# A change to a kernel

A Trainium2 kernel in Tile. Each change is traced through the code before it is run; then its result is given, and at the end why.

## The inputs

From the reference program:

~~~python
D_MODEL = 2048
BATCH = 1
SEQ = 256
DEPTH = 1
HEAD_DIM = 128
H_A = 4
H_B = 6
H_C = 6
N_HEADS = H_A + H_B + H_C
H_SOFT = H_B + H_C
MIX_WIDTH = N_HEADS * HEAD_DIM
N_BRANCH = 3
D_FF = -(-(8 * D_MODEL) // (3 * 256)) * 256
Q_BLOCK = 128
MOBA_BLOCK = 256
MOBA_TOPK = 3
MOBA_Q_CHUNK = 32
DILATIONS = ((128, 1), (512, 4), (2048, 16))
BAND_BLOCK = 128
N_BUCKETS = 32
MAX_DISTANCE = 2048
RMS_EPS = 1e-6
NEG_INF = -1e30
kernel_name = 'hybrid_sb_moba_dilated_block'
_drawn_inputs = setup_inputs
def setup_inputs(seed: int = 0) -> dict:
    key = jax.random.key(seed)
    ks = jax.random.split(key, 11)
    def nrm(k, shape, s):
        return jax.random.normal(k, shape, jnp.float32) * s
    return {
        'x': nrm(ks[0], (BATCH, SEQ, D_MODEL), 1.0),
        'g_mix': 1.0 + nrm(ks[1], (DEPTH, D_MODEL), 0.02),
        'w_in': nrm(ks[2], (DEPTH, D_MODEL, 3 * MIX_WIDTH + N_BRANCH * D_MODEL), D_MODEL ** -0.5),
        'q_gain': 1.0 + nrm(ks[3], (DEPTH, H_SOFT, HEAD_DIM), 0.02),
        'k_gain': 1.0 + nrm(ks[4], (DEPTH, H_SOFT, HEAD_DIM), 0.02),
        'w_branch': nrm(ks[5], (DEPTH, MIX_WIDTH, D_MODEL), (MIX_WIDTH / N_BRANCH) ** -0.5),
        'w_out': nrm(ks[6], (DEPTH, D_MODEL, D_MODEL), D_MODEL ** -0.5),
        'g_ffn': 1.0 + nrm(ks[7], (DEPTH, D_MODEL), 0.02),
        'w_gu': nrm(ks[8], (DEPTH, D_MODEL, 2 * D_FF), D_MODEL ** -0.5),
        'w_down': nrm(ks[9], (DEPTH, D_FF, D_MODEL), D_FF ** -0.5),
        'rel_bias': nrm(ks[10], (N_BUCKETS, H_SOFT), 0.5),
    }
def setup_inputs(seed=0):
    import zlib
    import numpy as np
    out = dict(_drawn_inputs(seed))
    spreads = {}
    factors = {'g_mix': 5.4, 'q_gain': 8.0, 'k_gain': 8.0, 'g_ffn': 4.011}
    for name, (base, spread) in spreads.items():
        noise = np.random.default_rng([zlib.crc32(name.encode()), seed]).standard_normal(out[name].shape)
        drawn = base * np.exp(spread * noise) if base else spread * noise
        out[name] = __import__('jax').numpy.asarray(drawn.astype(out[name].dtype))
    for name, factor in factors.items():
        out[name] = (out[name] * factor).astype(out[name].dtype)
    return out
~~~

## The kernel

This version passes the check below. Parts that the changes do not touch are left out, as marked.

~~~python
from contextlib import ExitStack, nullcontext
import numpy as np
import concourse.bass as bass
import concourse.tile as tile
from concourse import mybir
from concourse._compat import with_exitstack
F32 = mybir.dt.float32
F32R = mybir.dt.float32r
U16 = mybir.dt.uint16
AF = mybir.ActivationFunctionType
ALU = mybir.AluOpType
AX = mybir.AxisListType
PSUM = bass.MemoryType.PSUM
DRAM = bass.MemoryType.DRAM
P = 128
D = 2048
S = 256
NT = S // P
KT = D // P
HD = 128
H_A, H_B, H_C = 4, 6, 6
NH = H_A + H_B + H_C
H_SOFT = H_B + H_C
D_FF = 5632
NF = D_FF // P
NB = 512
EPS = 1e-6
SCALE = HD ** -0.5
N_BUCKETS = 32
MAX_DISTANCE = 2048
NEG = -1e30
NDIST = 3 * P - 1
def distance_tables():
# ... lines 34 to 44 left out
    extra = np.concatenate([np.tile(causal, (H_B, 1)), np.tile(dilated, (H_C, 1))])
    return onehot, extra.astype(np.float32)
@with_exitstack
def hybrid_block(ctx: ExitStack, tc: tile.TileContext, x, w_in, w_branch, w_out, w_gu, w_down, rel_bias,
# ... lines 49 to 51 left out
    consts = ctx.enter_context(tc.tile_pool(name="consts", bufs=1))
    small = ctx.enter_context(tc.tile_pool(name="small", bufs=2))
    acc = ctx.enter_context(tc.tile_pool(name="acc", bufs=2, space=PSUM))
    tr = ctx.enter_context(tc.tile_pool(name="tr", bufs=2, space=PSUM))
    pat = ExitStack()
    att = pat.enter_context(tc.tile_pool(name="att", bufs=1, space=PSUM))
    dram = ctx.enter_context(tc.tile_pool(name="dram", bufs=1, space=DRAM))
    consts.tile([P, 276], F32, name="fill")
    fac = consts.tile([P, P], F32, name="fac")
    nc.scalar.dma_start(fac, factors)
    g1, g2 = fac[:, 0:KT], fac[:, KT:2 * KT]
    q_gain, k_gain = (fac[:, 2 * KT + i * H_SOFT:2 * KT + (i + 1) * H_SOFT] for i in range(2))
    ident = consts.tile([P, P], F32, name="ident")
    nc.gpsimd.memset(ident, 0.0)
    tc.keep_in_program_order(nc.gpsimd.affine_select(out=ident, in_=ident, compare_op=ALU.not_equal, fill=1.0, base=0,
                                                     pattern=[[-1, P]], channel_multiplier=1))
    def pool(stack, name, side, bufs=1):
        return stack.enter_context(tc.tile_pool(name=name, bufs=bufs, side=side, reuse_waits="tile"))
    h2_stack, ph1, pm, pgx = ExitStack(), ExitStack(), ExitStack(), ExitStack()
    LINE = 512
    pool(ctx, "rim", "right").tile([P, (LINE - 32) // 4], F32, name="rim")
    wpool = pool(ctx, "wpool", "right", 5)
    scratch = pool(ctx, "scratch", "right", 12)
    gx = pool(pgx, "gx", "right", 2)
    def half_kb(dt=F32):
        return scratch.tile([P, NB], dt, name="sc")
    turn = ["ps", "qs"]
    def banks():
        turn.reverse()
        return [acc.tile([P, NB], F32, name=turn[1]) for _ in range(2)]
    def fetch(dst, src):
        tc.keep_in_program_order(nc.sync.dma_start(dst, src))
    def split(hi, lo, src, pin=False):
        cast, rest = nc.scalar.copy(hi, src), nc.vector.tensor_sub(lo, src, hi.bitcast(F32))
        if pin:
            tc.keep_in_program_order(cast)
            tc.keep_in_program_order(rest)
        return cast, rest
    def block(w, k, col0):
        return w[col0 // NB, k // 2]
    def raw_weights(w, row0, c, col0):
        raw = wpool.tile([P, 2, NB], F32, name="w_raw", bufs=4)
        return raw, nc.sync.dma_start(raw, block(w, row0 // P + c, col0))
    def weights(w, row0, k0, nk, col0, there=()):
        for i, c in enumerate(range(k0, nk, 2)):
            raw = there[i] if i < len(there) else raw_weights(w, row0, c, col0)[0]
            hi = wpool.tile([P, 2, NB], F32R, name="w_hi")
            lo = wpool.tile([P, 2, NB], F32R, name="w_lo")
            split(hi, lo, raw)
            for k in range(2):
                yield c + k, hi[:, k, :], lo[:, k, :]
    stages, slow_stages = [], []
    def advance(queue):
        while queue:
            try:
                next(queue[0])
                return
            except StopIteration:
                queue.pop(0)
    def finish_stages(queue):
        while queue:
            advance(queue)
    def project(acts, k0, w, row0, nk, col0, ps=None, done=0, there=(), last=1):
        ps = ps or banks()
        held = []
        for k, w_hi, w_lo in weights(w, row0, done, nk, col0, there):
            if k:
                advance(stages)
            if k % 2 == 0 and k:
                advance(slow_stages)
            held.append((k, w_hi, w_lo))
            if k < nk - last or k == nk - 1:
                for t in range(NT):
                    for kk, hi, lo in held:
                        product(ps[t], *acts.plain(t, k0 + kk), hi, lo, kk == 0, kk == nk - 1)
                held = []
        return ps
    def woven(w):
        return w.rearrange("p (a b) -> p b a", a=2)
    def product(ps, ah, al, wh, wl, start=False, stop=False):
        how = dict(skip_group_check=True)
        wh, wl = woven(wh), woven(wl)
        nc.tensor.matmul(ps, ah, wh, start=start, stop=False, **how)
        nc.tensor.matmul(ps, ah, wl, start=False, stop=False, **how)
        nc.tensor.matmul(ps, al, wh, start=False, stop=stop, **how)
    def rsqrt_mean(dst, ss, n, cols):
        for _ in rsqrt_parts(dst, ss, n, cols):
            pass
    def rsqrt_parts(dst, ss, n, cols, after=nullcontext, done=None):
        v = small.tile([P, cols], F32, name=f"rs_v{cols}")
        nc.vector.tensor_scalar(v, ss, 1.0 / n, EPS, op0=ALU.mult, op1=ALU.add)
        y = small.tile([P, cols], F32, name=f"rs_y{cols}")
# ... lines 144 to 148 left out
        if done is not None:
            done.append(last)
        yield
        t = small.tile([P, cols], F32, name=f"rs_t{cols}")
# ... lines 153 to 158 left out
    def transpose4(src):
        pt = tr.tile([P, 4, P], F32, name="tr")
        for i in range(4):
            nc.tensor.transpose(pt[:, i, :], src[:, i * P:(i + 1) * P], ident)
        return pt
    class Columns:
        def __init__(self, pl, name, nk):
            self.hi, self.lo = (pl.tile([P, nk, S], F32R, name=f"{name}_{n}") for n in ("hi", "lo"))
        def put(self, c, t, src):
            k, q = slice(4 * c, 4 * c + 4), slice(t * P, (t + 1) * P)
            split(self.hi[:, k, q], self.lo[:, k, q], src)
        def plain(self, t, k):
            return self.hi[:, k, t * P:(t + 1) * P], self.lo[:, k, t * P:(t + 1) * P]
    def sums(t0, t1, pin=False):
        a11, a12, a21, a22 = (a[:, 2 * kh:2 * kh + 2, :] for a in (t0, t1) for kh in range(2))
        first = nc.vector.tensor_sub(a22, a21, a22)
        if pin:
            tc.keep_in_program_order(first)
        nc.vector.tensor_sub(a21, a11, a21)
        nc.vector.tensor_sub(a11, a22, a11)
        nc.vector.tensor_add(a12, a12, a11)
    SUM_AT = {3: (1, 0), 5: (1, 1), 6: (0, 0), 7: (0, 1)}
    class Sums:
        def __init__(self, pl, name, wc, alloc=True):
            self.wc, self.name, self.s = wc, name, {}
            if alloc:
                for c in wc:
                    self.place(pl, c)
        def place(self, pl, c):
            self.s[c] = [pl.tile([P, 4, S], F32R, name=f"{self.name}_s{n}{c}") for n in ("hi", "lo")]
        def put_sums(self, c, t0, t1, whole=None):
            sums(t0, t1)
            if whole is not None:
                split(*self.s[c], whole)
            else:
                for t, a in enumerate((t0, t1)):
                    split(*[x[:, :, t * P:(t + 1) * P] for x in self.s[c]], a)
        def form(self, f, c, j):
            if f in SUM_AT:
                kh, t = SUM_AT[f]
                return [x[:, 2 * kh + j, t * P:(t + 1) * P] for x in self.s[c]]
            return self.plain(*{1: (0, 4 * c + j), 2: (0, 4 * c + 2 + j), 4: (1, 4 * c + 2 + j)}[f])
    class Chunks(Sums):
        def __init__(self, pl, name, n, wc, alloc=True):
            super().__init__(pl, name, wc, False)
            self.t = {}
            if alloc:
                for c in range(n):
                    self.place(pl, c)
        def place(self, pl, c):
            if c in self.wc:
                super().place(pl, c)
                self.t[c] = [[pl.tile(sh, F32R, name=f"{self.name}_{t}{n}{c}") for n in ("hi", "lo")]
                             for t, sh in enumerate(([P, 4, P], [P, 2, P]))]
            else:
                self.t[c] = [pl.tile([P, 4, S], F32R, name=f"{self.name}_{n}{c}") for n in ("hi", "lo")]
        def put(self, c, t, src):
            if c in self.wc:
                split(*self.t[c][t], src[:, 2:4] if t else src)
            else:
                split(*[x[:, :, t * P:(t + 1) * P] for x in self.t[c]], src)
        def plain(self, t, k):
            c, i = k // 4, k % 4
            if c in self.wc:
                return [x[:, i - 2 if t else i] for x in self.t[c][t]]
            return [x[:, i, t * P:(t + 1) * P] for x in self.t[c]]
    class Both(Sums):
        def __init__(self, pl, cols, wc):
            super().__init__(pl, "b", wc)
            self.plain = cols.plain
    WC = (0, 1)
    def load(w, k, col0, pl=None):
        raw = pl.tile([P, 2, NB], F32, name="g_raw", bufs=6 if pl is gx else 4) if pl else wpool.tile([P, 2, NB], F32, name="w_raw", bufs=4)
        (nc.sync.dma_start if w is w_down else fetch)(raw, block(w, k, col0))
        return raw
    def parts(src):
        hi = wpool.tile([P, 2, NB], F32R, name="w_hi")
        lo = wpool.tile([P, 2, NB], F32R, name="w_lo")
        with tc.issue_after(fence.pop().ins) if fence else nullcontext():
            split_last[:] = split(hi, lo, src)
        advance(stages)
        split_count[0] += 1
        if split_count[0] % 2:
            advance(slow_stages)
        return hi, lo
    split_count = [0]
    doubled = []
    split_last, fence = [], []
    def snapshot(ps):
        sb = half_kb()
        nc.scalar.copy(sb, ps)
        return sb
    def add_into(dsts, srcs):
        for d, a in zip(dsts, srcs):
            tc.keep_in_program_order(nc.vector.tensor_add(d, d, a))
    def quarter(acts, w, kh, col0):
        return [load(w, 4 * c + 2 * kh, col0, gx) for c in acts.wc]
    def begin_pair(acts, w, colA, colB):
        b11, b12 = (quarter(acts, w, 0, col0) for col0 in (colA, colB))
        p11 = [parts(b) for b in b11]
        u = [gx.tile([P, 2, NB], F32, name="u") for _ in acts.wc]
        for a, b, d in zip(b11, b12, u):
            nc.vector.tensor_add(d, a, b)
        b21 = quarter(acts, w, 1, colA)
        return p11, b12, u, b21, [parts(b) for b in (u if w is w_gu else b21)]
    def project_pair(acts, w, colA, colB, begun=None, nxt=None, by_dma=False):
        cols = (colA, colB)
        X, Y = banks()
        Z, V = others()
        def form(ps, f, srcs, start, stop, split=False):
            for i, c in enumerate(acts.wc):
                wh, wl = srcs[i] if split else parts(srcs[i])
                for j in range(2):
                    product(ps, *acts.form(f, c, j), wh[:, j], wl[:, j], start and i + j == 0,
                            stop and i + j == len(acts.wc))
        def rest(n, k, p0, p1, start=False, stop=False, raw=None):
            wh, wl = parts(raw or load(w, k, cols[n]))
            for t, ps in ((1, p1), (0, p0)):
                for j in range(2):
                    product(ps, *acts.plain(t, k + j), wh[:, j], wl[:, j], bool(start and t == 1 and j == 0), stop and j == 1)
        ks = [k for c in range(KT // 4) if c not in acts.wc for k in (4 * c, 4 * c + 2)]
        p11, b12, u, b21, second = begun or begin_pair(acts, w, colA, colB)
        form(X, 1, p11, True, True, True)
        if w is w_gu:
            tc.keep_in_program_order(nc.scalar.copy(Y, X))
            form(Z, 5, second, True, True, True)
            doubled[:] = [tc.keep_in_program_order(nc.scalar.copy(V, Z))]
            form(Y, 2, b21, False, False)
        else:
            s1 = snapshot(X)
            form(Y, 2, second, True, False, True)
            form(Z, 5, u, True, True)
            z5 = snapshot(Z)
        plain = [load(w, k, colB) for k in ks[:2]]
        b22 = quarter(acts, w, 1, colB)
        if by_dma:
            for d, a in zip(b12, b22):
                nc.gpsimd.dma_start(d, a, accum_op=ALU.add)
        rest(1, ks[0], Z, V, start=w is not w_gu, raw=plain[0])
        rest(1, ks[1], Z, V, raw=plain[1])
        add_into(u, b22)
        form(X, 6, u, False, True)
        for d, a in zip(u, b21):
            nc.gpsimd.dma_start(d, a, accum_op=ALU.add)
        x2 = snapshot(X)
        rest(1, ks[2], Z, V)
# ... lines 305 to 308 left out
        rest(1, ks[3], Z, V, stop=True)
        c22 = half_kb()
        if w is w_gu:
            nc.vector.tensor_sub(c22, V, x3)
# ... lines 313 to 315 left out
        form(Z, 3, b22, False, True)
        c12 = half_kb()
        nc.vector.tensor_sub(c12, Z, x2)
        for k in ks[:2]:
# ... lines 320 to 324 left out
        if w is w_gu:
            return (Y, X, c12, c22), ahead
        c11 = half_kb()
        nc.vector.tensor_add(c11, Y, s1)
        return (c11, X, c12, c22), ahead
    def idle(n):
        nothing = tr.tile([P, NB], F32, name="tr")
        for _ in range(n):
            tc.keep_in_program_order(nc.tensor.matmul(nothing.rearrange("p (n q) -> p n q", q=P), zeros,
                                                      zeros[:, None, :].to_broadcast([P, NB // P, P]),
                                                      start=True, stop=True))
    x1 = dram.tile([NT, P, D], F32, name="x1")
    p1 = pool(ph1, "p1", "left")
    o_raw = p1.tile([P, NH, S], F32, name="o_raw")
    h = Columns(p1, "h", KT)
    hs = Both(p1, h, WC)
    pa = pool(pat, "pa", "left", 2)
    zeros = half_kb(F32R)[:, :P]
    nc.vector.memset(zeros.bitcast(F32), 0.0)
    def load_x(c, queue):
        xc = [half_kb() for _ in range(NT)]
        for t in range(NT):
            queue(xc[t], x[t * P:(t + 1) * P, c * NB:(c + 1) * NB])
        return xc
    def to_h(acts, src, c, t, g, by_scalar=False):
        pt = transpose4(src)
        tmp = half_kb().rearrange("p (k q) -> p k q", k=4)
        if by_scalar:
            for i in range(4):
                nc.scalar.activation(tmp[:, i], pt[:, i], AF.Copy, scale=g[:, 4 * c + i:4 * c + i + 1])
        else:
            nc.vector.tensor_mul(tmp, pt, g[:, 4 * c:4 * c + 4, None].to_broadcast([P, 4, P]))
        acts.put(c, t, tmp)
        return tmp
    def squares(xc, dst, c, pin=False):
        for t in range(NT):
            sq = nc.scalar.activation(half_kb(), xc[t], AF.Square, accum_out=dst[:, t, c:c + 1])
            if pin:
                tc.keep_in_program_order(sq)
    ss1 = small.tile([P, NT, 2], F32, name="ss1", bufs=1)
    rstd = small.tile([P, NT], F32, name="rstd", bufs=1)
    gq = consts.tile([P, H_SOFT], F32, name="gq")
# ... lines 367 to 369 left out
    for c in range(2, 4):
        whole[c] = gx.tile([P, NT, 4, P], F32, name="g_raw", bufs=6)
    columns = {c: [whole[c][:, t] for t in range(NT)] for c in range(4)}
    raws = [wpool.tile([P, 2, NB], F32, name="w_raw", bufs=4) for _ in range(2)]
# ... lines 374 to 382 left out
    for k in (4, 6):
        raw, issue = raw_weights(w_in, 0, k, V0)
        tc.keep_in_program_order(issue)
        there.append(raw)
    for c in range(2, 4):
        fetch(whole[c], across[c])
    def next_columns(c, t):
        col, g = columns[c][t], g1[:, 4 * c:4 * c + 4]
        if c == 3:
            for i in range(4):
                nc.scalar.activation(col[:, i], col[:, i], AF.Copy, scale=g[:, i:i + 1])
        else:
            nc.vector.tensor_mul(col, col, g[:, :, None].to_broadcast([P, 4, P]))
        h.put(c, t, col)
    def first_columns(t, n, w):
        k = slice(n, n + w)
        c = columns[0][t][:, k]
        nc.vector.tensor_mul(c, c, g1[:, k, None].to_broadcast([P, w, P]))
        nc.scalar.copy(h.hi[:, k, t * P:(t + 1) * P], c)
    def low_part(t, n):
        q, k = slice(t * P, (t + 1) * P), slice(n, n + 2)
        nc.vector.tensor_sub(h.lo[:, k, q], columns[0][t][:, k], h.hi[:, k, q].bitcast(F32))
    ps0 = banks()
    his, los = ([wpool.tile([P, 2, NB], F32R, name=f"w_{n}") for _ in range(2)] for n in ("hi", "lo"))
    W_HI, W_LO = ([t[k // 2][:, k % 2] for k in range(4)] for t in (his, los))
    RAW = [raws[k // 2][:, k % 2] for k in range(4)]
    how = dict(skip_group_check=True, stop=False)
    def high(k):
        nc.scalar.copy(W_HI[k], RAW[k])
    def low(k):
        nc.vector.tensor_sub(W_LO[k], RAW[k], W_HI[k].bitcast(F32))
    def high_high(t, k):
        nc.tensor.matmul(ps0[t], h.plain(t, k)[0], woven(W_HI[k]), start=k == 0, **how)
    def high_low(t, k):
        nc.tensor.matmul(ps0[t], h.plain(t, k)[0], woven(W_LO[k]), start=False, **how)
    def low_high(t, k):
        nc.tensor.matmul(ps0[t], h.plain(t, k)[1], woven(W_HI[k]), start=False, **how)
# ... lines 420 to 455 left out
    def rest_of_x():
        for c in range(2, 4):
            for t in range(NT):
                next_columns(c, t)
                yield
    def load_rows():
        for t in range(NT):
            for n in range(2):
                rows.append(gx.tile([P, 2 * NB], F32, name="g_raw", bufs=6))
                fetch(rows[-1], x[t * P:(t + 1) * P, 2 * n * NB:2 * (n + 1) * NB])
                yield
    def squares_of_rows():
        for i, row in enumerate(rows):
            yield
            tc.keep_in_program_order(nc.scalar.activation(row, row, AF.Square,
                                                          accum_out=ss1[:, i // 2, i % 2:i % 2 + 1]))
    def scale_late(gate, c, b):
        sst = small.tile([P, NT], F32, name="sst", bufs=1)
        nc.vector.tensor_reduce(sst, ss1, op=ALU.add, axis=AX.X)
        rsqrt_mean(rstd, sst, D, NT)
        for _ in range(8):
            yield
        v = heads["v", 0]
        for t in range(NT):
            tc.keep_in_program_order(nc.scalar.activation(v[:, t, :], v[:, t, :], AF.Copy, scale=rstd[:, t:t + 1]))
            yield
        keep_gate(c, b, gate)
        tc.keep_in_program_order(nc.scalar.preload_act_table_set("natural_log_exp_and_others"))
        yield
    def sums_of_h():
        for c in WC:
            sums(*columns[c], True)
            yield
            for t in range(NT):
                split(*[x[:, :, t * P:(t + 1) * P] for x in hs.s[c]], columns[c][t])
                yield
    stages.append(rest_of_x())
    before = pa.tile([P, P], F32, name="before", bufs=1)
    nc.gpsimd.memset(before, 1.0)
    nc.gpsimd.affine_select(out=before, in_=before, compare_op=ALU.is_gt, fill=0.0, base=0,
                            pattern=[[1, P]], channel_multiplier=-1)
    neg_after = pa.tile([P, P], F32, name="neg_after", bufs=1)
    nc.gpsimd.memset(neg_after, -1.0)
    nc.gpsimd.affine_select(out=neg_after, in_=neg_after, compare_op=ALU.is_gt, fill=0.0, base=0,
                            pattern=[[-1, P]], channel_multiplier=1)
    neg_ones = pa.tile([P, P], F32, name="neg_ones", bufs=1)
    nc.gpsimd.memset(neg_ones, -1.0)
    vec = dram.tile([H_SOFT, NDIST], F32, name="vec")
    def parameters():
        nc.vector.tensor_mul(gq, q_gain, k_gain)
        nc.vector.tensor_scalar(gq, gq, SCALE, None, op0=ALU.mult)
        yield
        oh_sb, ex_sb, rb_sb = (half_kb() for _ in range(3))
        fetch(oh_sb[:N_BUCKETS, :NDIST], onehot)
        fetch(ex_sb[:H_SOFT, :NDIST], extra)
# ... lines 511 to 513 left out
        pb = tr.tile([P, 4 * P], F32, name="tr")
        nc.tensor.matmul(pb[:H_SOFT, :NDIST], rb_sb[:N_BUCKETS, :H_SOFT], oh_sb[:N_BUCKETS, :NDIST], start=True, stop=True)
        nc.vector.tensor_add(ex_sb[:H_SOFT, :NDIST], ex_sb[:H_SOFT, :NDIST], pb[:H_SOFT, :NDIST])
        nc.gpsimd.dma_start(vec, ex_sb[:H_SOFT, :NDIST])
        yield
    stages.append(parameters())
    stages.append(load_rows())
    def backwards(a):
        return a[..., ::-1]
    W0, W1 = 2 * S, 2 * P
    def diag_blocks(a):
        return (a[:, 0:W0].rearrange("p (h q) -> p h q", h=2)[:, :, 0:P],
                a[:, W0:W0 + W1].rearrange("p (h q) -> p h q", h=2))
    def finish(h0, po):
        nc.scalar.copy(o_raw[:, h0:h0 + 2, :], po)
    def stick_breaking(hl, qT, kT, v):
        z = att.tile([P, 2 * NB], F32, name="att")
# ... lines 531 to 536 left out
        l = pa.tile([P, n], F32, name="p", bufs=1)
# ... lines 538 to 540 left out
        sp = pa.tile([P, n], F32, name="pT", bufs=1)
# ... lines 542 to 550 left out
        c = att.tile([P, 2 * NB], F32, name="att")
# ... lines 552 to 562 left out
        po = tr.tile([P, 2, S], F32, name="tr")
# ... lines 564 to 569 left out
    def softmax_pair(h0, hl, qT, kT, v, bias):
        s = att.tile([P, 2 * NB], F32, name="att")
# ... lines 572 to 577 left out
        p = pa.tile([P, n], F32, name="p", bufs=1)
# ... lines 579 to 582 left out
        st = pa.tile([P, 3, 4], F32, name="sm_st")
        nc.vector.tensor_reduce(st[:, 0, 0:2], p[:, 0:W0].rearrange("p (h k) -> p h k", h=2), op=ALU.max,
                                axis=AX.X, negate=True)
        nc.vector.tensor_reduce(st[:, 0, 2:4], p[:, W0:n].rearrange("p (h k) -> p h k", h=2), op=ALU.max,
                                axis=AX.X, negate=True)
        spans = [slice(0, S), slice(S, W0), slice(W0, W0 + P), slice(W0 + P, n)]
        for j, sl in enumerate(spans):
            nc.scalar.activation(p[:, sl], p[:, sl], AF.Exp, bias=st[:, 0, j:j + 1], accum_out=st[:, 1, j:j + 1])
        nc.vector.reciprocal(st[:, 2, :], st[:, 1, :])
        for j, sl in enumerate(spans):
            nc.vector.tensor_scalar(p[:, sl], p[:, sl], st[:, 2, j:j + 1], None, op0=ALU.mult)
        for _ in range(5):
            yield
        pT2 = pa.tile([P, 6 * P], F32, name="pT", bufs=1)
        pTs = [pT2[:, :3 * P], pT2[:, 3 * P:]]
        for i in range(2):
            pt = tr.tile([P, 4 * P], F32, name="tr")
            nc.tensor.transpose(pt[:, 0:P], p[:, W0 + i * P:W0 + (i + 1) * P], ident)
            nc.tensor.transpose(pt[:, P:2 * P], p[:, i * S:i * S + P], ident)
            nc.tensor.transpose(pt[:, 2 * P:3 * P], p[:, i * S + P:(i + 1) * S], ident)
            nc.scalar.copy(pTs[i].rearrange("p (b q) -> p b q", b=3),
                           backwards(pt[:, :3 * P].rearrange("p (b q) -> p b q", b=3)))
            yield
        yield
        po = tr.tile([P, 2, S], F32, name="tr")
# ... lines 608 to 612 left out
    def rows_to_columns(g, sbs, dst):
        for i in (0, 2, 3):
            tc.keep_in_program_order(nc.scalar.activation(sbs[i], sbs[i], AF.Copy, scale=rstd[:, i % NT:i % NT + 1]))
            if i != 2:
                yield
        if g:
            ss = pa.tile([P, 4 * NT * 2], F32, name="ss", bufs=1)
            for i, sb in enumerate(sbs):
                junk = half_kb()
                for hd in range(4):
                    cols = slice(hd * HD, (hd + 1) * HD)
                    tc.keep_in_program_order(nc.scalar.activation(junk[:, cols], sb[:, cols], AF.Square,
                                                                  accum_out=ss[:, 4 * i + hd:4 * i + hd + 1]))
                    if hd % 2:
                        yield
            rr = pa.tile([P, 4 * NT * 2], F32, name="rr", bufs=1)
            rsqrt_mean(rr, ss, HD, 4 * NT * 2)
            yield
        for i, sb in enumerate(sbs):
            if g:
                sb3 = sb.rearrange("p (h d) -> p h d", h=4)
                nc.vector.tensor_mul(sb3, sb3, rr[:, 4 * i:4 * i + 4, None].to_broadcast([P, 4, HD]))
            yield
            j, t = divmod(i, NT)
            pt = transpose4(sb)
            d = dst[j][:, :, t * P:(t + 1) * P]
            if j:
                nc.scalar.copy(d, pt)
            elif g:
                hs = 4 * g - H_A
                nc.vector.tensor_mul(d, backwards(pt), gq[:, hs:hs + 4, None].to_broadcast([P, 4, P]))
            else:
                nc.scalar.activation(d, pt, AF.Copy, scale=SCALE)
        yield
    def attention(g, qT, kT, v):
        biases = []
        if g:
            for hl in (0, 2):
                bias = pa.tile([P, 2, S], F32, name="bias")
                nc.gpsimd.dma_start(bias, bass.AP(tensor=vec.tensor, offset=vec.offset + (4 * g - H_A + hl) * NDIST,
                                                  ap=[[1, P], [NDIST, 2], [1, S]]))
                biases.append(bias)
        for hl in (0, 2):
            if g:
                yield from softmax_pair(4 * g + hl, hl, qT, kT, v, biases[hl // 2])
            else:
                yield from stick_breaking(hl, qT, kT, v)
            yield
    gate_mem = dram.tile([3, 4, NT, P, NB], F32, name="gate_mem")
    def keep_gate_rows(c, b, t, src, pin=False):
        gt = half_kb()
        op = nc.scalar.activation(gt, src, AF.Sigmoid, scale=rstd[:, t:t + 1])
        if pin:
            tc.keep_in_program_order(op)
        nc.gpsimd.dma_start(gate_mem[b, c, t], gt)
    def keep_gate(c, b, srcs):
        for t in range(NT):
            keep_gate_rows(c, b, t, srcs[t])
    def gates_late(which):
        for at in which:
            keep_gate_rows(*at, True)
            yield
    heads = {}
    def keep_v(g, ps):
        if g == 2:
            v = o_raw[:, 12:16, :].rearrange("p h q -> p (h q)").rearrange("p (t n) -> p t n", t=NT)
        else:
            if g == 1:
                finish_stages(slow_stages)
            v = pa.tile([P, NT, NB], F32, name="v", bufs=1)
        heads["v", g] = v
        for t in range(NT):
            if g:
                nc.scalar.activation(v[:, t, :], ps[t], AF.Copy, scale=rstd[:, t:t + 1])
            else:
                nc.scalar.copy(v[:, t, :], ps[t])
    def attend(g):
        slow_stages.append(attention(g, *heads["qk", g], heads["v", g]))
    def keep_qk(g, q0, q1, k0, k1):
        sbs = [q0, half_kb(), k0, k1]
        nc.scalar.activation(sbs[1], q1, AF.Copy, scale=rstd[:, 1:2])
        heads["qk", g] = qkT = [pa.tile([P, 4, S], F32, name=f"{n}T") for n in "qk"]
        if g:
            stages.append(rows_to_columns(g, sbs, qkT))
        else:
            slow_stages.append(rows_to_columns(g, sbs, qkT))
            attend(g)
    chunks = [(c, b) for c in range(4) for b in range(3)]
    units = [("v", 0), ("gate", chunks[0]), ("qk", 0), ("qk", 1), ("vv", (1, 2)), ("qk", 2), ("qk", 3)]
    units += [("vg", (3, chunks[1]))] + [("gates", chunks[i:i + 2]) for i in range(2, len(chunks), 2)]
    def gate_col(c, b):
        return 3 * NH * HD + b * D + c * NB
    def pair_of(kind, what):
        if kind == "qk":
            return hs, w_in, what * NB, NH * HD + what * NB
        if kind == "gates":
            return hs, w_in, gate_col(*what[0]), gate_col(*what[1])
        if kind == "vv":
            return hs, w_in, V0 + what[0] * NB, V0 + what[1] * NB
        if kind == "vg":
            return hs, w_in, V0 + what[0] * NB, gate_col(*what[1])
    def in_turn():
        turn.reverse()
        return [acc.tile([P, NB], F32, name=turn[1]) for _ in range(2)]
    def beside():
        return [acc2.tile([P, NB], F32, name=n) for n in "zv"]
    def split_o(k0):
        for k, steps in ((k0, 12), (k0 + 4, 4)):
            for _ in range(steps):
                yield
            split(o.hi[:, k:k + 4, :], o.lo[:, k:k + 4, :], o_raw[:, k:k + 4, :], True)
    others = in_turn
    ahead = None
    for (kind, what), after in zip(units, units[1:] + [(None, None)]):
        if kind == "gates" and what[0] == chunks[8]:
            finish_stages(slow_stages)
            pat.close()
            acc2 = ctx.enter_context(tc.tile_pool(name="acc2", bufs=1, space=PSUM))
            others = beside
            o = Columns(pool(ph1, "o", "left"), "o", NH)
        if kind == "gates" and what[0] in (chunks[8], chunks[10]):
            stages.append(split_o(0 if what[0] == chunks[8] else NH // 2))
        nxt = pair_of(*after)
        if kind in ("qk", "gates", "vv", "vg"):
            ps, ahead = project_pair(*pair_of(kind, what), ahead, nxt, others is in_turn)
            if others is in_turn:
                turn.reverse()
        else:
            ps = project(h, 0, w_in, 0, KT, V0 + what * NB if kind == "v" else gate_col(*what),
                         *((ps0, 4, there) if (kind, what) == ("v", 0) else ()))
            ahead = begin_pair(*nxt) if nxt else None
        finish_stages(stages)
        if (kind, what) == ("v", 0):
            keep_v(0, ps)
            stages.append(squares_of_rows())
            slow_stages.append(sums_of_h())
        elif kind == "vv":
            keep_v(1, ps[:2])
            keep_v(2, ps[2:])
            attend(1)
        elif kind == "qk":
            if what == 3:
                finish_stages(slow_stages)
                attend(2)
            keep_qk(what, *ps)
        elif kind == "vg":
            keep_v(3, ps[:2])
            keep_gate(*what[1], ps[2:])
            attend(3)
        elif kind == "gate":
            stages.append(scale_late([snapshot(ps[t]) for t in range(NT)], *what))
        else:
            (c0, b0), (c1, b1) = what
            keep_gate_rows(c0, b0, 1, ps[1])
            late = gates_late([(c0, b0, 0, ps[0]), (c1, b1, 0, ps[2]), (c1, b1, 1, ps[3])])
            if slow_stages:
                finish_stages([late])
            else:
                stages.append(late)
    pgx.close()
    tc.keep_in_program_order(nc.scalar.preload_act_table_set("natural_log_exp_and_others"))
    m = Columns(pool(pm, "pm", "right"), "m", KT)
    def to_m(c, srcs):
        for t in range(NT):
            m.put(c, t, transpose4(srcs[t]))
            yield
    for c in range(4):
        ms = [half_kb() for _ in range(NT)]
        for b, (k0, nk) in enumerate(((0, H_A), (H_A, H_B), (H_A + H_B, H_C))):
            gt = [half_kb() for _ in range(NT)]
            for t in range(NT):
                nc.gpsimd.dma_start(gt[t], gate_mem[b, c, t])
            ps = project(o, k0, w_branch, k0 * P, nk, c * NB)
            for t in range(NT):
                if b == 0:
                    nc.vector.tensor_mul(ms[t], ps[t], gt[t])
                else:
                    nc.vector.tensor_mul(gt[t], ps[t], gt[t])
                    nc.vector.tensor_add(ms[t], ms[t], gt[t])
        stages.append(to_m(c, ms))
    finish_stages(stages)
    ph1.close()
    pe = pool(ctx, "pe", "left")
    h2 = Chunks(pool(h2_stack, "h2p", "left"), "h", KT // 4, WC)
    def next_h(c, xc):
        hs = []
        for t in range(NT):
            hs.append(to_h(h2, xc[t], c, t, g2))
            yield
        if c in WC:
            h2.put_sums(c, *hs)
            yield
    ss2 = small.tile([P, NT, 4], F32, name="ss2", bufs=1)
    def keep_x1(c, ps, xc):
        for t in range(NT):
            nc.vector.tensor_add(xc[t], ps[t], xc[t])
            nc.gpsimd.dma_start(x1[t, :, c * NB:(c + 1) * NB], xc[t])
        squares(xc, ss2, c)
        stages.append(next_h(c, xc))
    gx = pool(h2_stack, "gx2", "left", 2)
    for c in range(4):
        xc = load_x(c, nc.gpsimd.dma_start)
        ps = project(m, 0, w_out, 0, KT, c * NB)
        if c == 3:
            ahead = begin_pair(h2, w_gu, 0, D_FF)
        keep_x1(c, ps, xc)
    pm.close()
    pr = pool(ctx, "pr", "right")
    gd = pool(ctx, "gd", "right", 4)
    planes = pool(h2_stack, "planes", "left", 2)
    rstd2 = small.tile([P, NT], F32, name="rstd2", bufs=1)
    def second_norm():
        sst2 = small.tile([P, NT], F32, name="sst2", bufs=1)
        nc.vector.tensor_reduce(sst2, ss2, op=ALU.add, axis=AX.X)
        while not doubled:
            yield
        behind = [doubled[0]]
        for i, _ in enumerate(rsqrt_parts(rstd2, sst2, D, NT, lambda: tc.issue_after(behind.pop().ins), fence)):
            for _ in range(6 if i else 4):
                yield
            behind.append(split_last[i])
        yield
        tc.keep_in_program_order(nc.scalar.preload_act_table_set("silu_and_others"))
        yield
    stages.append(second_norm())
    a_mem = dram.tile([NF // 4, P, 4, S], F32, name="a_mem")
    WD = (4, 6, 8)
    ORDER = [0, 1, 2, 4, 3, 6, 5, 8, 7, 9, 10]
    EARLY = 3
    a = Chunks(None, "a", NF // 4, WD, False)
    for c in ORDER[:EARLY]:
        a.place(pe, c)
    def keep_a(c, t, part):
        if c in ORDER[:EARLY]:
            a.put(c, t, part)
        else:
            nc.gpsimd.dma_start(a_mem[c, :, :, t * P:(t + 1) * P], part)
    def to_a(c, srcs):
        if c == D_FF // NB - 1:
            for t in range(NT):
                pt = transpose4(srcs[t])
                st = half_kb().rearrange("p (k q) -> p k q", k=4)
                nc.scalar.copy(st, pt)
                keep_a(c, t, st)
                yield
            return
        turned = []
        for t in range(NT):
            halves = planes.tile([P, 2, NB], U16, name="halves")
            with tc.issue_after(doubled[0].ins):
                nc.scalar.copy(halves, srcs[t].bitcast(U16).rearrange("p (n h) -> p h n", h=2))
            for _ in range(3 if t else 1):
                yield
            turned.append(planes.tile([P, 8, P], U16, name="turned"))
            sent = nc.scalar.dma_start_transpose(turned[t], halves.rearrange("p h n -> p (h n)"))
            if t:
                tc.keep_in_program_order(sent)
            yield
            yield
        for _ in range(4):
            yield
        for t in range(NT):
            st = half_kb()
            tc.keep_in_program_order(nc.scalar.copy(
                st.bitcast(U16).rearrange("p (k q h) -> p h k q", k=4, h=2),
                turned[t].rearrange("p (h k) q -> p h k q", h=2)))
            keep_a(c, t, st.rearrange("p (k q) -> p k q", k=4))
            yield
            yield
    for c in range(D_FF // NB):
        nxt = (h2, w_gu, (c + 1) * NB, D_FF + (c + 1) * NB) if c + 1 < D_FF // NB else None
        (g0, g1_, u0, u1), ahead = project_pair(h2, w_gu, c * NB, D_FF + c * NB, ahead, nxt)
        sg = [half_kb() for _ in range(NT)]
        for t, (g, u) in enumerate(((g0, u0), (g1_, u1))):
            nc.scalar.activation(sg[t], g, AF.Silu, scale=rstd2[:, t:t + 1])
            nc.vector.scalar_tensor_tensor(sg[t], u, rstd2[:, t:t + 1], sg[t], op0=ALU.mult, op1=ALU.mult)
        stages.append(to_a(c, sg))
    raw_a = {}
    def fetch_a(c):
        raw_a[c] = pr.tile([P, 4, S], F32, name="a_raw", bufs=2)
        nc.gpsimd.dma_start(raw_a[c], a_mem[c])
    def take_a(c):
        a.place(pd, c)
        raw = raw_a[c]
        if c in WD:
            t0, t1 = (raw[:, :, t * P:(t + 1) * P] for t in range(NT))
            split(*a.t[c][0], t0, True)
            yield
            split(*a.t[c][1], t1[:, 2:4], True)
            yield
            sums(t0, t1, True)
            yield
            split(*a.s[c], raw, True)
        else:
            split(*a.t[c], raw, True)
        yield
    h2_stack.close()
    pd = pool(ctx, "pd", "left")
    rest_at = dict(zip(ORDER[EARLY:], (0, 8, 12, 19, 24, 29, 35, 42)))
    def take_rest():
        step = 0
        fetch_a(ORDER[EARLY])
        fetch_a(ORDER[EARLY + 1])
        for i, c in enumerate(ORDER[EARLY:]):
            while step < rest_at[c]:
                step += 1
                yield
            for _ in take_a(c):
                step += 1
                yield
            if i + 2 < len(rest_at):
                fetch_a(ORDER[EARLY + i + 2])
    stages.append(take_rest())
    def sums_again(c, room):
        raw = pr.tile([P, 4, S], F32, name="a_raw", bufs=2)
        nc.gpsimd.dma_start(raw, a_mem[c])
        for _ in range(4):
            yield
        sums(*(raw[:, :, t * P:(t + 1) * P] for t in range(NT)), True)
        yield
        split(*a.t[room], raw, True)
        a.s[c] = a.t[room]
        yield
    def down_pair(c0, mine, spare, queues, sevenths, again={}):
        own = dict(zip(((0, 0), (1, 0), (0, 1), (1, 1)), mine()))
        begun = set()
        xc = {}
        for t in range(NT):
            for n in range(2):
                xc[t, n] = half_kb()
                nc.gpsimd.dma_start(xc[t, n], x1[t, :, c0 + n * NB:c0 + (n + 1) * NB])
        def into(ps, lhs, wh, wl, last=False):
            for j in range(2):
                product(ps, *lhs(j), wh[:, j], wl[:, j], id(ps) not in begun, last and j == 1)
                begun.add(id(ps))
        def rest(c, n, kh, last=False):
            k = 4 * c + 2 * kh
            wh, wl = parts(load(w_down, k, c0 + n * NB))
            for t in range(NT):
                into(own[t, n], lambda j: a.plain(t, k + j), wh, wl, last)
        def form(ps, f, c, src, last=False):
            wh, wl = parts(src)
            into(ps, lambda j: a.form(f, c, j), wh, wl, last)
        def seven(c, f1, f5, f6, f7, last):
            def quarter(kh, n):
                return load(w_down, 4 * c + 2 * kh, c0 + n * NB, gd)
            b11 = quarter(0, 0)
            form(f1, 1, c, b11, last)
            yield bool(again)
            b12 = quarter(0, 1)
            u = gd.tile([P, 2, NB], F32, name="u", bufs=1)
            tc.keep_in_program_order(nc.vector.tensor_add(u, b11, b12))
            form(f5, 5, c, u, last)
            yield bool(again)
            b22 = quarter(1, 1)
            nc.vector.tensor_add(u, u, b22)
            if not again:
                form(f6, 6, c, u, last)
# ... lines 971 to 982 left out
                return
            nc.gpsimd.dma_start(b12, b22, accum_op=ALU.add)
            form(f6, 6, c, u, last)
            b21 = quarter(1, 0)
            if last:
                tc.keep_in_program_order(nc.vector.tensor_add(u, u, b21))
            else:
                nc.gpsimd.dma_start(u, b21, accum_op=ALU.add)
            yield True
            form(own[0, 1], 3, c, b22)
# ... lines 993 to 999 left out
        def combine(f1, f5, f6, f7):
            s1 = snapshot(f1)
            nc.vector.tensor_add(xc[0, 0], xc[0, 0], s1)
            nc.vector.tensor_add(s1, f6, s1)
            s3 = half_kb()
            nc.vector.tensor_add(s3, f7, s1)
            s5 = snapshot(f5)
            yield
            nc.vector.tensor_add(xc[1, 0], xc[1, 0], s3)
            nc.vector.tensor_sub(s1, s5, s1)
            nc.vector.tensor_add(xc[0, 1], xc[0, 1], s1)
            nc.vector.tensor_sub(s3, s5, s3)
            nc.vector.tensor_add(xc[1, 1], xc[1, 1], s3)
            yield
        def by_sevens():
            f = spare()
            for c in sevenths:
                yield from seven(c, *f, c == sevenths[-1])
            yield from combine(*f)
        sevens = by_sevens()
        plain = [(c, n, kh) for c in ORDER if c not in sevenths for kh in range(2) for n in range(2)]
        if not again:
            for i, at in enumerate(plain[:-4]):
                rest(*at)
                if i >= 6:
                    next(sevens, None)
        steps = iter(plain[:-4] if again else [])
        for now in sevens:
            at = next(steps, None) if now else None
            if at:
                rest(*at)
                if at[0] in again and at[1:] == (1, 1):
                    stages.append(sums_again(again[at[0]], at[0]))
        for at in steps:
            rest(*at)
        for n in range(2):
            for kh in range(2):
                rest(plain[-1][0], n, kh, kh == 1)
            for t in range(NT):
                for half in range(2):
                    n0 = half * (NB // 2)
                    cols = slice(n0, n0 + NB // 2)
                    y = xc[t, n]
                    nc.vector.tensor_add(y[:, cols], own[t, n][:, cols], y[:, cols])
                    queues[half].dma_start(
                        out[t * P:(t + 1) * P, c0 + n * NB + n0:c0 + n * NB + n0 + NB // 2], y[:, cols])
    def in_acc():
        return banks() + banks()
    def elsewhere():
        return [acc2.tile([P, NB], F32, name=n) for n in "zv"] + [tr.tile([P, NB], F32, name="tr") for _ in range(2)]
    down_pair(0, in_acc, elsewhere, (nc.scalar, nc.gpsimd), WD)
    down_pair(2 * NB, elsewhere, in_acc, (nc.scalar, nc.sync), WD + (3, 5), {0: 3, 1: 5})
_INS = ["x", "w_in", "w_branch", "w_out", "w_gu", "w_down", "rel_bias"]
def by_blocks(w):
    rows, columns = w.shape[1:]
    w = w[0].reshape(rows // (2 * P), 2, P, columns // NB, NB // 2, 2)
    w = w.transpose(3, 0, 2, 1, 5, 4)
    return np.ascontiguousarray(w).reshape(columns // NB, rows // (2 * P), P, 2, NB)
def kernel(**inputs):
    import concourse.bacc as bacc
    from concourse.bass_utils import run_bass_kernel_spmd
    nc = bacc.Bacc("TRN2", target_bir_lowering=False, num_devices=1, dynamic_dma_scratch_size=4096)
    given = {name: np.ascontiguousarray(inputs[name]) for name in _INS}
    for name in ("w_in", "w_branch", "w_out", "w_gu", "w_down"):
        given[name] = by_blocks(given[name])
    given["onehot"], given["extra"] = distance_tables()
# ... lines 1066 to 1071 left out
    for name, a in given.items():
        arrays[f"in_{name}"] = a
        args.append(nc.dram_tensor(f"in_{name}", a.shape, mybir.dt.from_np(a.dtype), kind="ExternalInput").ap())
    args.append(nc.dram_tensor("out_0", (1, S, D), F32, kind="ExternalOutput").ap())
# ... lines 1076 to 1080 left out
~~~

## The check

Each version is built for the chip and then run in the instruction-level simulator with its race detector on. The run must end, and the outputs must be finite and agree with the reference within bounds. A version can fail by a data race, a semaphore race, a deadlock, NaN or inf, wrong values, a read of memory that it has not written, or a refusal by the build. The simulator fills memory that was never written with NaN and refuses most reads of bytes that still belong to an earlier tile. Tile gives a tile its slot at its first write; tiles of one tag take their slots in the order in which the code first writes them, while other ready work may be reordered; a deadlock over slots is found when the kernel is built.

## Change 1, to the kernel above

~~~diff
--- before.py
+++ after.py
@@ -772,10 +772,42 @@
     pgx.close()
     tc.keep_in_program_order(nc.scalar.preload_act_table_set("natural_log_exp_and_others"))
     m = Columns(pool(pm, "pm", "right"), "m", KT)
+    planes1 = pool(ph1, "planes1", "left")
+    def send(src):
+        halves = planes1.tile([P, 2, NB], U16, name="halves", bufs=2)
+        tc.keep_in_program_order(nc.scalar.copy(halves, src.bitcast(U16).rearrange("p (n h) -> p h n", h=2)))
+        yield
+        turned = planes1.tile([P, 8, P], U16, name="turned", bufs=2)
+        tc.keep_in_program_order(nc.scalar.dma_start_transpose(turned, halves.rearrange("p h n -> p (h n)")))
+        return turned
+    def join(turned):
+        st = half_kb()
+        tc.keep_in_program_order(nc.scalar.copy(
+            st.bitcast(U16).rearrange("p (k q h) -> p h k q", k=4, h=2),
+            turned.rearrange("p (h k) q -> p h k q", h=2)))
+        return st.rearrange("p (k q) -> p k q", k=4)
+    def rest_for(n):
+        for _ in range(n):
+            yield
     def to_m(c, srcs):
-        for t in range(NT):
-            m.put(c, t, transpose4(srcs[t]))
-            yield
+        if c == 3:
+            for t in range(NT):
+                m.put(c, t, transpose4(srcs[t]))
+                yield
+            return
+        yield
+        first = yield from send(srcs[0])
+        yield from rest_for(5)
+        second = yield from send(srcs[1])
+        yield from rest_for(4)
+        m.put(c, 0, join(first))
+        later.append((c, 1, second))
+        yield
+    later = []
+    def to_m_late(c, t, turned):
+        yield from rest_for(3)
+        m.put(c, t, join(turned))
+        yield
     for c in range(4):
         ms = [half_kb() for _ in range(NT)]
         for b, (k0, nk) in enumerate(((0, H_A), (H_A, H_B), (H_A + H_B, H_C))):
@@ -789,6 +821,8 @@
                 else:
                     nc.vector.tensor_mul(gt[t], ps[t], gt[t])
                     nc.vector.tensor_add(ms[t], ms[t], gt[t])
+        if later:
+            stages.append(to_m_late(*later.pop()))
         stages.append(to_m(c, ms))
     finish_stages(stages)
     ph1.close()
~~~

### Trace

1. The hunks.
 - Hunk 1a: new pool `planes1` on the left in `ph1`, tags `halves` ([P,2,512] U16) and `turned` ([P,8,128] U16), `bufs=2` each.
 - Hunk 1b: `send` is a pinned ScalarE copy into `halves`, one yield, then a pinned transposing DMA from the scalar queue into `turned`.
 - Hunk 1c: `join` is a pinned ScalarE copy from `turned` into a scratch tile. `rest_for(n)` yields n times.
 - Hunk 1d: `to_m` keeps the old path only for `c == 3`. Otherwise it sends both row tiles, joins the first and leaves the second in `later`. `to_m_late` joins that second one.
 - Hunk 2: after the three projects of a column, one `later` entry, if any, becomes a stage ahead of the new `to_m(c, ms)`.

2. Space. `halves` and `turned` take 2048 bytes per partition each, so `planes1` takes 4·2048 = 8192. Left: `p1` is o_raw 16384 + h 32768 + hs 16384 = 65536; with `o` 32768 and `planes1` 8192 this is 106496. Right: rim 480, wpool 16384 + 20480 + 20480 = 57344, scratch 12·2048 = 24576, m 32768, in all 115168. The sum is 221664. The later w_gu stage has left 24576 + 45056 + 32768 + 8192 = 110592 and right 480 + 57344 + 24576 + 8192 + 20480 = 111072, also 221664, beside the same consts and small. That stage already fits in the passing version, so `planes1` fits.

3. Is each operand legal? `src.bitcast(U16)` makes 1024 half-words of 512 floats, and `"p (n h) -> p h n"` gives [P,2,512], which matches `halves`. The transpose input is [128,1024] with 2-byte elements and the output is [128,8,128] in SBUF. The Trainium skill (DMA page) asks for HWDGE, a 2-byte dtype, an SBUF destination and a partition count that is a multiple of 16; all hold. `join` views `turned` as h, k, q, which mirrors the split into halves. Are two transposing streams open at once? Every transpose here is issued from nc.scalar, one stream, so the corruption warning of that page does not apply. This closes.

4. The number of advances per column. `project` has `if k: advance(stages)`, with nk = 4, 6, 6, so 3 + 5 + 5 = 13 advances per c. At c = 0 the only possible content of `stages` is `late`, with three yields, which those 13 exhaust. After c = 0 the queue is [to_m(0)].

5. The steps of one `to_m`, by advance:
 - 1: bare `yield`.
 - 2: first `halves` copy.
 - 3: first transpose, then the first of five rests (3 to 7).
 - 8: second `halves` copy.
 - 9: second transpose, then the first of four rests (9 to 12).
 - 13: `m.put(c, 0, join(first))` and `later.append((c, 1, second))`.
 `to_m_late` uses four: three rests, then the join in the fourth.

6. Column c = 1: advances 1 to 13 run to_m(0) steps 1 to 13. The last one appends to `later`, so `if later:` is true, and the queue becomes [to_m(0) spent, late(0), to_m(1)]. The turned tiles so far are T0 (joined) and T1 (pending in late(0)).

7. Column c = 2: advance 1 drops to_m(0) and takes late(0); advance 4 joins T1. Advances 5 to 13 run to_m(1) steps 1 to 9. T2 is written at step 3 and T3 at step 9. Both slots were free by then, because the joins of T0 and T1 stand earlier. At the end `later` is empty, since step 13 of to_m(1) has not run. The queue becomes [to_m(1) at step 9, to_m(2)].

8. Column c = 3: advances 1 to 4 run to_m(1) steps 10 to 13. T2 is joined and `later` receives (1, 1, T3). Nothing pops it until the end of this column. Advances 5 to 13 run to_m(2) steps 1 to 9. Step 3, at advance 7, writes T4, which takes the slot T2 freed. Step 9, at advance 13, writes T5.

9. Which slot can T5 have? `turned` has `bufs=2`. T3 occupies one; its only reader is `join` inside late(1), which is appended after this column's projects, and behind to_m(2) in the queue. T4 occupies the other; its reader is `join(first)` at step 13 of to_m(2), reached only in `finish_stages(stages)`. Both readers therefore come after T5's write in the code.

10. Can a reader be moved ahead of T5's write? The write is `tc.keep_in_program_order(nc.scalar.dma_start_transpose(turned, ...))`, and each join is `tc.keep_in_program_order(nc.scalar.copy(...))`. All are issued on the scalar queue and pinned to program order. T5's transpose waits for the release of T3 or T4, the release waits for a join, and each join is held behind T5's transpose. The cycle has no other exit, and it does not depend on timing. Slots are assigned while the kernel is built, so the build meets it.

11. Do the neighbouring tags add a cycle? `halves` is read by its transpose one step after its copy, so its two slots always come free, until T5's transpose stalls. Scratch: around advance 12 of a column the live tiles are the older ms, the newer two ms, a pair or two of gt and one st, below 12. With slots taken from a free pool this closes.

12. The last column of the hand-over. The final order is to_m(2) steps 10 to 13, late(1), to_m(3). Step 13 of to_m(2) appends (2, 1, T5) to `later`, and no line after it pops that entry. `m.hi[:, 8:12, 128:256]` and its `lo` would then never be written, although `project(m, 0, w_out, 0, KT, c * NB)` reads k = 8..11 with t = 1. This is a second fault, an unwritten read, but it would show only when the program runs.

13. Race check. `halves`, `turned` and `m` are all Tile tiles whose accesses Tile orders with semaphores. `planes1` closes with `ph1` after `finish_stages`. No unordered access appears.

14. Weighing. Two faults stand: the third `turned` tile that is wanted while two are pending behind it on the same pinned queue, and the lost entry for c = 2, t = 1. The first is certain from the counts 13 and 17 and is met while the slots are assigned; the second needs a run. The forecast is a deadlock found by the build. Were the pinned order looser than it reads, the unwritten part of `m` would fail the run instead.

Verdict before the run: it deadlocks (chance of passing: 3 in 100).

### Result

The version deadlocked.

~~~text
DeadlockException: Deadlock detected!
Tile turned_5525 (needed by I-5526, InstDmaTransposeAnt from kernel.py::781) is waiting for a slot of tag 'turned' (without tag= or offset=, a tile's tag is its name) of pool 'planes1' (bufs=2); all of that tag's slots are held by turned_5339, turned_5451.
Tile w_hi_5722 (needed by I-5724, InstTensorCopy from kernel.py::85) is waiting for a slot of tag 'w_hi' (without tag= or offset=, a tile's tag is its name) of pool 'wpool' (bufs=5); all of that tag's slots are held by w_hi_5632, w_hi_5650, w_hi_5668, w_hi_5686, w_hi_5704.
Tile w_raw_5832 (needed by I-5833, InstDMACopy from kernel.py::94) is waiting for a slot of tag 'w_raw' (without tag= or offset=, a tile's tag is its name) of pool 'wpool' (bufs=4); all of that tag's slots are held by w_raw_5720, w_raw_5752, w_raw_5779, w_raw_5814.
If the tiles on a line above must be live at the same time, raise bufs= for their tag or give some of them another tag.
  line 1110, in kernel: with tile.TileContext(nc, schedule_with_timeline_sim=True) as tc:
~~~

## Trying a fix

Steps 9 and 10 found it: turned_5525 is T5, wanted by I-5526, while turned_5339 (T3) and turned_5451 (T4) hold both slots. The w_hi and w_raw lines are likely its backlog. Joining within to_m before the next sends also closes step 12's loss.

~~~diff
--- before.py
+++ after.py
@@ -802,7 +802,6 @@
         yield from rest_for(4)
         m.put(c, 0, join(first))
-        later.append((c, 1, second))
-        yield
-    later = []
+        yield
+        yield from to_m_late(c, 1, second)
     def to_m_late(c, t, turned):
         yield from rest_for(3)
@@ -822,6 +821,4 @@
                     nc.vector.tensor_mul(gt[t], ps[t], gt[t])
                     nc.vector.tensor_add(ms[t], ms[t], gt[t])
-        if later:
-            stages.append(to_m_late(*later.pop()))
         stages.append(to_m(c, ms))
     finish_stages(stages)
~~~

Each to_m now takes 17 advances and joins both its turned tiles before the next to_m sends, so at most two are pending. The third column's second tile is no longer lost. Columns 1 to 3 leave to_m(2) after step 5, and finish_stages ends it. Its two ms tiles live longer, but ms, gt and st stay below 12 scratch slots. Space is unchanged. The pinned scalar order remains the main risk. Chance of passing: 88 in 100.

The patched version passed the check.

The build and the simulator both accept the patched version, so the deadlock and the lost entry are cured for the check; it was not run on a chip. "Each to_m now takes 17 advances" is true of columns 0 to 2 only; column 3 yields twice. The diff adds no pin; it moves the second join in the pinned order. `to_m(2)` still has twelve steps after column 3's projects, and `finish_stages(stages)` runs them with no project between.

## Why change 1 failed

The deciding rule is in the code and the message: a tag has `bufs` slots, a slot frees only after its tile's last access (here its reader), and a reader that is pinned behind a write on the same queue cannot move ahead of it. Here every slot's reader stood behind the write that needed a slot. Before the change `to_m` used `transpose4` and `m.put` in one step, with no `turned` tile kept across a yield.

The second fault has its own rule: a hand-over list needs a reader after its last append. The patched version has no such list.

On a chip. The build stops while the instructions are being ordered, so no program exists and nothing reaches a chip.

The trace in hindsight. Steps 9 and 10 decided it, and they hold. The recount agrees: 13 advances per column, T3 at advance 13 of column 2, T4 and T5 at advances 7 and 13 of column 3; the space sum 221664 also recounts. The result settles that the build meets the cycle and reports no space refusal first. The second fault of step 12, the unpopped (2, 1, T5) entry, was never run on its own; the patched version lacks it, since `to_m` runs `to_m_late` itself.

To carry over. When a staged generator hands a tile to a second stage that is queued later, count advances per column and check that, where reader and write are pinned on the same queue, the readers of a held tile stand in code before the write that needs its slot again. Check also that the last hand-over is taken up.
